# A change to a kernel

A Trainium2 kernel in raw Bass for eight cores. Each change is traced through the code before it is run; then its result is given, and at the end why.

## The inputs

From the reference program:

~~~python
D_MODEL = 1024
BATCH = 8
SEQ = 2048
DEPTH = 1
DEC_BATCH = 128
DEC_SEQ = 8
S5_WIDTH = D_MODEL // 2
S5_GROUP = 16
S5_GROUPS = S5_WIDTH // S5_GROUP
S5_STATE = 64
GM_WIDTH = D_MODEL // 2
GM_HEADS = 8
GM_HEAD_DIM = GM_WIDTH // GM_HEADS
CHUNK = 128
D_FF = ((8 * D_MODEL // 3 + 127) // 128) * 128
CONV_W = 3
IN_COLS = S5_WIDTH + 2 * GM_WIDTH + 2 * D_MODEL
EPS = 1e-6
def setup_inputs(seed: int = 0) -> dict:
    key = jax.random.key(seed)
    ks = jax.random.split(key, 40)
    f32 = jnp.float32
    def nrm(k, shape, scale):
        return jax.random.normal(k, shape, f32) * scale
    n_idx = jnp.arange(S5_STATE, dtype=f32)
    return {
        'x_prompt': nrm(ks[0], (BATCH, SEQ, D_MODEL), 1.0),
        'x_sample': nrm(ks[1], (DEC_BATCH, DEC_SEQ, D_MODEL), 1.0),
        'c_prompt': nrm(ks[2], (BATCH, D_MODEL), 1.0),
        'c_sample': nrm(ks[3], (DEC_BATCH, D_MODEL), 1.0),
        'state_ssm_re': nrm(ks[4], (DEPTH, DEC_BATCH, S5_GROUPS, S5_STATE), 0.5),
        'state_ssm_im': nrm(ks[5], (DEPTH, DEC_BATCH, S5_GROUPS, S5_STATE), 0.5),
        'state_ffn_conv': nrm(ks[6], (DEPTH, DEC_BATCH, CONV_W - 1, 2 * D_FF), 1.0),
        'norm1_g': 1.0 + nrm(ks[7], (DEPTH, D_MODEL), 0.02),
        'norm2_g': 1.0 + nrm(ks[8], (DEPTH, D_MODEL), 0.02),
        'w_ada': nrm(ks[9], (DEPTH, D_MODEL, 6 * D_MODEL), 0.3 * D_MODEL ** -0.5),
        'b_ada': nrm(ks[10], (DEPTH, 6 * D_MODEL), 0.02),
        'w_in': nrm(ks[11], (DEPTH, D_MODEL, IN_COLS), D_MODEL ** -0.5),
        's5_a_re': -0.5 + nrm(ks[12], (DEPTH, S5_GROUPS, S5_STATE), 0.01),
        's5_a_im': jnp.pi * n_idx + nrm(ks[13], (DEPTH, S5_GROUPS, S5_STATE), 0.01),
        's5_log_dt': jax.random.uniform(ks[14], (DEPTH, S5_GROUPS), f32, math.log(1e-3), math.log(1e-1)),
        's5_b_re': nrm(ks[15], (DEPTH, S5_GROUPS, S5_STATE, S5_GROUP), (2.0 * S5_GROUP) ** -0.5),
        's5_b_im': nrm(ks[16], (DEPTH, S5_GROUPS, S5_STATE, S5_GROUP), (2.0 * S5_GROUP) ** -0.5),
        's5_c_re': nrm(ks[17], (DEPTH, S5_GROUPS, S5_GROUP, S5_STATE), (2.0 * S5_STATE) ** -0.5),
        's5_c_im': nrm(ks[18], (DEPTH, S5_GROUPS, S5_GROUP, S5_STATE), (2.0 * S5_STATE) ** -0.5),
        's5_d': nrm(ks[19], (DEPTH, S5_GROUPS, S5_GROUP), 0.5),
        'w_s5_glu': nrm(ks[20], (DEPTH, S5_WIDTH, 2 * D_MODEL), S5_WIDTH ** -0.5),
        'b_s5_glu': nrm(ks[21], (DEPTH, 2 * D_MODEL), 0.02),
        'gm_ln_g': 1.0 + nrm(ks[22], (DEPTH, GM_WIDTH), 0.02),
        'gm_ln_b': nrm(ks[23], (DEPTH, GM_WIDTH), 0.02),
        'gm_w_sp': nrm(ks[24], (DEPTH, GM_HEADS, CHUNK, CHUNK), CHUNK ** -0.5),
        'gm_b_sp': 1.0 + nrm(ks[25], (DEPTH, GM_HEADS, CHUNK), 0.02),
        'w_gm_out': nrm(ks[26], (DEPTH, GM_WIDTH, D_MODEL), GM_WIDTH ** -0.5),
        'w_out': nrm(ks[27], (DEPTH, D_MODEL, D_MODEL), D_MODEL ** -0.5),
        'w_up': nrm(ks[28], (DEPTH, D_MODEL, 2 * D_FF), D_MODEL ** -0.5),
        'w_conv': nrm(ks[29], (DEPTH, CONV_W, 2 * D_FF), CONV_W ** -0.5),
        'b_conv': nrm(ks[30], (DEPTH, 2 * D_FF), 0.02),
        'w_down': nrm(ks[31], (DEPTH, D_FF, D_MODEL), D_FF ** -0.5),
        'final_g': 1.0 + nrm(ks[32], (D_MODEL,), 0.02),
    }
~~~

## The kernel

This version passes the check below. Parts that the changes do not touch are left out, as marked.

~~~python
import contextlib
import math
import numpy as np
import concourse.bass as bass
import concourse.mybir as mybir
from concourse.bass_utils import run_bass_kernel_spmd
F32 = mybir.dt.float32
BF16 = mybir.dt.bfloat16
I32 = mybir.dt.int32
AF = mybir.ActivationFunctionType
ALU = mybir.AluOpType
NCORES = 8
D = 1024
T = 2176
NT = 17
# ... lines 16 to 39 left out
def stage_front(nc, K):
    pb, pp, ident, hT, uT = K.pb, K.pp, K.ident, K.hT, K.uT
    with contextlib.ExitStack() as ph:
# ... lines 43 to 56 left out
        NX = 8
        xt = [mk("xt%d" % i, [128, D]) for i in range(NX)]
        dg = [mk("dg%d" % i, [128, 128]) for i in range(NX)]
# ... lines 60 to 108 left out
        s_x = [K.sem("a_x_slot%d" % i) for i in range(NX)]
        s_sq, s_sd, s_rc, s_dg = K.sem("a_sumsq"), K.sem("a_std"), K.sem("a_rstd"), K.sem("a_diag")
        s_tr, s_eva, s_evd, s_smp = K.sem("a_turned"), K.sem("a_hT_act"), K.sem("a_hT_dve"), K.sem("a_sample_gained")
        s_ups, s_ua = K.sem("u_psum"), K.sem("u_evict")
        def ss(t):
            return K.rs_all[:, t:t + 1]
# ... lines 115 to 118 left out
        with nc.Block() as block:
            @block.sync
            def _(e):
# ... lines 122 to 126 left out
                for ri, src in enumerate((K.cre, K.cim)):
                    for v in range(2):
                        e.dma_start(out=Cn[ri][:, :, v, :], in_=src.rearrange("(b g) h p -> (g h) b p", b=4)).then_inc(s_C, 16)
                for ri, src in enumerate((K.bre, K.bim)):
# ... lines 131 to 137 left out
                for t in range(NX):
                    e.dma_start(out=xt[t][:], in_=K.x[t * 128:(t + 1) * 128, :]).then_inc(s_x[t], 16)
# ... lines 140 to 143 left out
                for t in range(NX, NT):
                    e.wait_ge(s_tr, 8 * ((t - NX) // 4 + 1))
                    e.dma_start(out=xt[t % NX][:], in_=K.x[t * 128:(t + 1) * 128, :]).then_inc(s_x[t % NX], 16)
# ... lines 147 to 171 left out
            def _(e):
# ... lines 173 to 230 left out
                def turn(b):
                    for k in range(8):
# ... lines 233 to 237 left out
                        for tt in range(4):
# ... lines 239 to 241 left out
                            ins = e.matmul(pb[g % 3][:, tt * 128:(tt + 1) * 128], xt[t % NX][:, k * 128:(k + 1) * 128], dg[t % NX][:], start=True, stop=True)
                        ins.then_inc(s_tr, 1)
                def turn_sample():
# ... lines 245 to 247 left out
                    for k in range(8):
                        ins = e.matmul(pb[k // 4][:, (k % 4) * 128:(k % 4 + 1) * 128], xt[0][:, k * 128:(k + 1) * 128], dg[0][:], start=True, stop=True)
                        if k % 4 == 3:
                            ins.then_inc(s_tr, 1)
# ... lines 252 to 283 left out
            def _(e):
# ... lines 285 to 311 left out
                def square(t):
                    e.wait_ge(s_x[t % NX], 16 * (t // NX + 1))
                    if t:
                        e.wait_ge(s_sq, t)
                    e.activation(K.junk[:], xt[t % NX][:], AF.Square, accum_out=ss(t)).then_inc(s_sq, 1)
                def root(t):
                    e.wait_ge(s_sq, t + 1)
                    e.activation(ss(t), ss(t), AF.Sqrt, scale=1.0 / D, bias=eps[:, 0:1]).then_inc(s_sd, 1)
# ... lines 320 to 326 left out
                def evict(b):
                    for k in range(0, 8, 2):
                        g = 8 * b + k
                        e.wait_ge(s_tr, g + 1)
# ... lines 331 to 378 left out
            def _(e):
# ... lines 380 to 502 left out
                def diag(t):
                    e.wait_ge(s_sd, t + 1)
                    e.reciprocal(ss(t), ss(t)).then_inc(s_rc, 1)
                    if t >= NX:
                        e.wait_ge(s_tr, 8 * ((t - NX) // 4 + 1))
                    e.wait_ge(s_rc, t + 1)
                    e.tensor_scalar(dg[t % NX][:], ident[:], ss(t), None, ALU.mult).then_inc(s_dg, 1)
                def evict(b, k):
                    g = 8 * b + k
                    e.wait_ge(s_tr, g + 1)
# ... lines 513 to 638 left out
                for h in range(2):
                    e.wait_ge(s_tr, 33 + h)
# ... lines 641 to 651 left out
def mod_rows(nc, K, mk, tag, bada, row, wad=None):
# ... lines 653 to 679 left out
def stage_s5(nc, K):
    pb, pp, ident, uT, gy5T, fin_p = K.pb, K.pp, K.ident, K.uT, K.gy5T, K.fin_p
    K.s_wgm = K.sem("g_w_in")
    K.s_out5 = K.sem("s_states_out")
    with contextlib.ExitStack() as ph:
# ... lines 685 to 709 left out
        at = {it: n for n, it in enumerate(ring)}
        upto = [sum(kind != "mod" for kind, _ in ring[:n + 1]) for n in range(len(ring))]
        with nc.Block() as block:
            @block.sync
            def _(e):
# ... lines 715 to 728 left out
                for ri, (dst_s, dst_p) in enumerate(((K.sreo, K.pre), (K.simo, K.pim))):
# ... lines 730 to 732 left out
                for ri, dst_p in enumerate((K.pre, K.pim)):
# ... lines 734 to 960 left out
    K.mw = [[mk("%s%d" % (nm, i), [128, kc, 128], BF16) for i in range(2)] for nm, kc in (("wga", 8), ("wgb", 8), ("wz1", 4), ("wz2", 4), ("wyb", 4))]
    K.s_mw = [K.sem("m_w_slot%d" % i) for i in range(2)]
# ... lines 963 to 971 left out
    K.load_mw = load_mw
def up_weights(nc, K):
    K.NW = 4
    K.wu = [K.gyR[:, i * 2048:(i + 1) * 2048].rearrange("p (k g c) -> p k g c", k=8, g=2) for i in range(K.NW)]
    K.s_wu = [K.sem("f_wup_slot%d" % i) for i in range(K.NW)]
    def load_wu(e, n):
        i = n % 22
        e.dma_start(out=K.wu[n % K.NW][:, :, 0, :], in_=cw(K.wup[:, i * 128:(i + 1) * 128])).then_inc(K.s_wu[n % K.NW], 16)
        e.dma_start(out=K.wu[n % K.NW][:, :, 1, :], in_=cw(K.wup[:, DFF + i * 128:DFF + (i + 1) * 128])).then_inc(K.s_wu[n % K.NW], 16)
    K.load_wu = load_wu
def stage_gm_merge(nc, K):
    pb, ident, hT, ygT, wGM = K.pb, K.ident, K.hT, K.ygT, K.wGM
    gy5Tf, mergedT, bgl, regA, regB = K.gy5Tf, K.mergedT, K.bgl, K.regA, K.regB
    with contextlib.ExitStack() as ph:
        def mk(name, shape, dt=F32):
            return ph.enter_context(nc.sbuf_tensor(name, list(shape), dt))
        gu = [regA[:, o:o + 2048].rearrange("p (a c) -> p a c", a=4) for o in (5632, 7680, 0, 5632)] + [regA[:, 7680:8192].rearrange("p (a c) -> p a c", a=4)]
        vg = [regB[:, 9472:9984]] + [regA[:, 2048 + i * 512:2560 + i * 512] for i in range(7)]
        lng_bc, lnb_bc, stmp_, svt = [regB[:, 4096 + i * 512:4608 + i * 512] for i in range(4)]
        stmp = stmp_.rearrange("p (a c) -> p a c", a=4)
        WmT, WmS = [regB[:, 6144 + i * 512:6656 + i * 512].bitcast(BF16).rearrange("p (h t) -> p h t", h=8) for i in range(2)]
        bm = [regB[:, 7168 + i * 512:7680 + i * 512].rearrange("p (a t) -> p a t", a=4) for i in range(2)]
        vb = [regB[:, 8192 + i * 256:8448 + i * 256].bitcast(BF16) for i in range(4)]
        lnb_b = regB[:, 9216:9472].bitcast(BF16)
        wst = [regB[:, 4096 + i * 1024:5120 + i * 1024].rearrange("p (k c) -> p k c", k=8) for i in range(2)]
        gm_p = regB[:, 8192:9216]
        tA = [mk("tA0", [128, 512]), K.junk[:].bitcast(F32)]
        tB = [regA[:, 8704 + i * 512:9216 + i * 512] for i in range(2)]
# ... lines 1000 to 1011 left out
        wad = [regB[:, i * 2048:(i + 1) * 2048].bitcast(BF16).rearrange("p (k c) -> p k c", k=8) for i in range(2)]
# ... lines 1013 to 1034 left out
        first = {c: min(n for n, it in enumerate(items) if it[0] == c) for c in range(8)}
        last = {c: max(n for n, it in enumerate(items) if it[0] == c) for c in range(8)}
        wout_at = {8 + 4 * c: c for c in range(8)}
        mbank = [4 + t % 4 for t in range(12)] + [5, 6, 7, 5, 6]
        tiles = [list(range(4 * b, min(4 * b + 4, NT))) for b in range(5)]
        with nc.Block() as block:
# ... lines 1041 to 1100 left out
            def _(e):
# ... lines 1102 to 1133 left out
                def merge(n):
# ... lines 1135 to 1165 left out
                    e.wait_ge(s_yg, min(4 * b + 4, NT))
# ... lines 1167 to 1334 left out
                    e.wait_ge(s_zb, 2 * n + 1)
                    e.tensor_tensor(ta[:, 0:tn], ta[:, 0:tn], tb[:, 0:tn], ALU.mult).then_inc(s_zb, 1)
                    e.wait_ge(s_yb, n + 1)
                    e.wait_ge(s_sb, n + 1)
                    e.tensor_tensor(tc[:, 0:tn], pb[4][:, 0:tn], tc[:, 0:tn], ALU.mult).then_inc(s_yc, 1)
                    e.wait_ge(s_zb, 2 * n + 2)
                    e.wait_ge(s_yc, n + 1)
                    if n == 0:
                        e.wait_ge(s_yg, 12)
                        e.wait_ge(s_vb, 12)
                    elif n == first[2]:
                        e.wait_ge(s_yg, 17)
                    e.tensor_tensor(mergedT[:, c, t0:t0 + tn], ta[:, 0:tn], tc[:, 0:tn], ALU.add).then_inc(s_mg, 1)
                    if n in wout_at:
                        c = wout_at[n]
                        ms = slice(c * 128, (c + 1) * 128)
                        e.wait_ge(s_gm, 32)
                        e.wait_ge(s_wst[c % 2], 16 * (c // 2 + 1))
                        e.tensor_tensor(K.wos[:, :, ms], wst[c % 2], gm_p[:, ms].unsqueeze(1).to_broadcast([128, 8, 128]), ALU.mult).then_inc(s_wos, 1)
                e.wait_ge(s_io, 4)
                e.tensor_single_scalar(cau, ti4, 0, ALU.is_ge).then_inc(s_b, 1)
                e.tensor_single_scalar(ti2, ti2, 3, ALU.arith_shift_right).then_inc(s_b, 1)
                e.tensor_single_scalar(E8, ti3, 0, ALU.is_equal).then_inc(s_b, 1)
                e.wait_ge(s_b, 2)
                e.tensor_tensor(bm8, ti1, ti2, ALU.is_equal).then_inc(s_b, 1)
                stats(0, (0, 1))
                e.wait_ge(s_b, 4)
                for g in range(2):
                    w = pb[6 + g].rearrange("p (h t) -> p h t", t=128)
                    e.wait_ge(s_wps, g + 1)
                    e.tensor_tensor(WmT[:, 4 * g:4 * g + 4, :], w, cau.unsqueeze(1).to_broadcast([128, 4, 128]), ALU.mult).then_inc(s_wm, 1)
                    e.tensor_tensor(W8[:, 4 * g:4 * g + 4, :], w[0:8, :, 0:8], cau[0:8, 0:8].unsqueeze(1).to_broadcast([8, 4, 8]), ALU.mult).then_inc(s_wm, 1)
                for g in range(2):
                    e.wait_ge(s_wm, 2 * g + 2)
                    for j in range(4):
                        h = 4 * g + j
                        ins = e.tensor_copy(A1[:, h, :].rearrange("p (n j) -> p n j", j=8), W8[:, h, :].unsqueeze(1).to_broadcast([8, 16, 8]))
                    ins.then_inc(s_a1, 1)
                stats(0, (2, 3))
                for g in range(2):
                    e.wait_ge(s_sps, g + 1)
                    e.tensor_tensor(WmS[:, 4 * g:4 * g + 4, :], pb[6 + g].rearrange("p (h t) -> p h t", t=128), bm8.unsqueeze(1).to_broadcast([128, 4, 128]), ALU.mult).then_inc(s_WS, 1)
                e.wait_ge(s_cb, 16)
                e.tensor_copy(lnb_b, lnb_bc).then_inc(s_lb, 1)
                stats(1, (0, 1))
                e.wait_ge(s_cs, 128)
                e.wait_ge(s_bps, 1)
                e.tensor_tensor(bm[0], pb[6].rearrange("p (a t) -> p a t", t=128), bsp[:], ALU.add).then_inc(s_bm, 1)
                e.wait_ge(s_bps, 2)
                e.tensor_tensor(bm[1].rearrange("p a (n j) -> p a n j", j=8), pb[7].rearrange("p (a n j) -> p a n j", n=16, j=8),
                                bsp[:, :, 0:8].unsqueeze(2).to_broadcast([128, 4, 16, 8]), ALU.add).then_inc(s_bm, 1)
                stats(1, (2, 3))
                e.wait_ge(s_bm, 2)
                for b in range(3):
                    scalars(b)
                    gain(b)
                    stats(b + 2, (0, 1))
                    out(tiles[b])
                    stats(b + 2, (2, 3))
                scalars(3)
                scalars(4)
                gain(3)
                gain(4)
                merge(0)
                out([12, 13])
                merge(1)
                out([14, 15])
                merge(2)
                out([16])
                e.tensor_tensor(svt, vg[0], lng_bc, ALU.mult).then_inc(s_sv, 1)
                e.wait_ge(s_sv, 1)
                e.tensor_tensor(svt, svt, lnb_bc, ALU.add).then_inc(s_sv, 1)
                for n in range(3, 40):
                    merge(n)
def stage_out(nc, K):
    pb, pp, mergedT, hT = K.pb, K.pp, K.mergedT, K.hT
    with contextlib.ExitStack() as ph:
        def mk(name, shape, dt=F32):
            return ph.enter_context(nc.sbuf_tensor(name, list(shape), dt))
        NX = 4
# ... lines 1415 to 1421 stand in the diff
        s_bc = [K.s_bc2, K.sem("o_mod_bc_in1")]
        s_x = K.s_xB
        s_st = [K.sem("o_store_slot%d" % i) for i in range(NX)]
        s_v = K.sem("o_dve_step")
        s_ps, s_gx, s_x1 = K.sem("o_psum"), K.sem("o_gated"), K.sem("o_x1")
        s_sq, s_sd, s_rc = K.sem("b_sumsq"), K.sem("b_std"), K.sem("b_rstd")
        s_gn, s_h, s_tr, s_ev = K.sem("b_gained"), K.sem("b_rows"), K.sem("b_turned"), K.sem("b_hT")
        def ss(t):
            return K.rs_all[:, NT + t:NT + t + 1]
        with nc.Block() as block:
            @block.sync
            def _(e):
                for t in range(3, NX):
                    e.dma_start(out=xt[t], in_=K.x[t * 128:(t + 1) * 128, :]).then_inc(s_x[t], 16)
                for k, dst in ((2, gs), (1, sh)):
                    c0 = 2048 + k * D
                    e.dma_start(out=dst[1], in_=K.modrow[1:17, c0:c0 + D].unsqueeze(1).to_broadcast([16, 8, D])).then_inc(s_bc[1], 16)
                for t in range(NT):
                    e.wait_ge(s_x1, 2 * t + 2)
                    e.dma_start(out=K.x1d[t * 128:(t + 1) * 128, :], in_=xt[t % NX]).then_inc(s_st[t % NX], 16)
                    u = t + NX - 1
                    if t and u < NT:
                        e.wait_ge(s_st[u % NX], 16 * (u // NX))
                        e.wait_ge(s_gn, u - NX + 1)
                        e.dma_start(out=xt[u % NX], in_=K.x[u * 128:(u + 1) * 128, :]).then_inc(s_x[u % NX], 16)
                for i in range(NX):
# ... lines 1448 to 1456 stand in the diff
                    t = step
                    if t < NT:
                        w = K.wos if t < 16 else K.wo
                        for h in range(2):
                            if t >= 2:
                                e.wait_ge(s_x1 if t < 18 else s_gx, 2 * (t - 2) + h + 1)
                            for k in range(8):
                                ins = e.matmul(pb[2 * (t % 2) + h], mergedT[:, k, t * 128:(t + 1) * 128], w[:, k, h * 512:(h + 1) * 512],
                                               start=(k == 0), stop=(k == 7))
                            ins.then_inc(s_ps, 1)
                    t = step - 2
                    if t >= 0:
                        e.wait_ge(s_h, t + 1)
                        if t >= 2:
                            e.wait_ge(s_ev, t - 1)
                        for k in range(8):
                            ins = e.transpose(pb[4 + t % 2].bitcast(BF16)[:, k * 128:(k + 1) * 128], hr[t % 2][:, k * 128:(k + 1) * 128], K.identb[:])
                        ins.then_inc(s_tr, 1)
            @block.scalar
            def _(e):
                e.wait_ge(s_v, 1)
                for step in range(NT + 2):
                    t = step
                    if t < NT:
                        e.wait_ge(s_x1, 2 * t + 2)
                        if t:
                            e.wait_ge(s_sq, t)
                        e.activation(K.junk[:], xt[t % NX], AF.Square, accum_out=ss(t)).then_inc(s_sq, 1)
                        e.wait_ge(s_sq, t + 1)
                        e.activation(ss(t), ss(t), AF.Sqrt, scale=1.0 / D, bias=eps[:, 0:1]).then_inc(s_sd, 1)
                    t = step - 2
                    if t >= 0:
                        e.wait_ge(s_tr, t + 1)
                        e.copy(hT[:, :, t * 128:(t + 1) * 128], pb[4 + t % 2].bitcast(BF16).rearrange("p (k c) -> p k c", c=128)).then_inc(s_ev, 1)
            @block.vector
            def _(e):
                e.memset(eps[:], EPS).then_inc(s_v, 1)
                for step in range(NT + 1):
                    t = step
                    if t < NT:
                        x1 = xt[t % NX]
                        e.wait_ge(s_x[t % NX], 16 * (t // NX + 1))
                        for h in range(2):
                            sl = slice(h * 512, (h + 1) * 512)
                            e.wait_ge(s_ps, 2 * t + h + 1)
# ... lines 1502 to 1507 stand in the diff
                    t = step - 1
                    if t >= 0:
                        sm = int(t == 16)
                        x1 = xt[t % NX]
                        if t == 0 or t == 16:
                            e.wait_ge(s_bc[sm], 32)
# ... lines 1514 to 1528 stand in the diff
    with contextlib.ExitStack() as ph:
        def mk(name, shape, dt=F32):
            return ph.enter_context(nc.sbuf_tensor(name, list(shape), dt))
        NW, wu, s_wu = K.NW, K.wu, K.s_wu
        wdn = mk("wdn", [128, 22, D], BF16)
        aT = mk("aT", [128, 22, 1152], BF16)
        Cg = [mk("Cg%d" % i, [128, 1024]) for i in range(2)]
        Cv = [mk("Cv%d" % i, [128, 1024]) for i in range(2)]
        Sg = [mk("Sg%d" % i, [128, 17, 8]) for i in range(2)]
        Sv = [mk("Sv%d" % i, [128, 17, 8]) for i in range(2)]
        tail = mk("tail", [128, 44, 34])
        x1t = [mk("x1t%d" % i, [128, D]) for i in range(2)]
        yt = mk("yt", [128, D])
        so = [yt[0:34, 0:512], yt[0:34, 512:1024]]
        eps = mk("eps", [128, 1])
        gf = [mk("gf_bc%d" % i, [128, D]) for i in range(2)]
        fg = mk("fg_bc", [128, D])
        s_bc = K.sem("f_gates_in")
        s_wd = K.sem("f_wdn_in")
        s_past = K.sem("f_past_taps")
        s_ps = K.sem("f_up_psum")
        s_dn = K.sem("f_down_psum")
        s_tp = K.sem("f_tail_psum")
        s_tap = K.sem("f_tap2")
        s_t1 = K.sem("f_dve_inner")
        s_free = K.sem("f_unit_done")
        s_scv = K.sem("f_sample_conv")
        s_ge, s_sge = K.sem("f_gelu"), K.sem("f_sample_gelu")
        s_at = K.sem("f_aT")
        s_x1 = [K.sem("f_x1_slot%d" % i) for i in range(2)]
        s_yg = K.sem("f_y_gated")
        s_yr = K.sem("f_y_residual")
        s_sq, s_sd, s_rc, s_y = K.sem("f_sumsq"), K.sem("f_std"), K.sem("f_rstd"), K.sem("f_y")
        s_yo = [K.sem("f_y_out_slot%d" % i) for i in range(2)]
        s_co = K.sem("f_tail_rows")
        s_cout = [K.sem("f_tail_out_slot%d" % i) for i in range(2)]
        UP_A = [("up", 0, i, w) for i in range(22) for w in "gv"]
        UP_B0 = [("up", 1, 0, w) for w in "gvs"]
        UP_B = [("up", 1, i, w) for i in range(1, 22) for w in "gvs"]
        units = (UP_A + UP_B0 + [("down", t) for t in range(8)] + UP_B + [("tail", b) for b in range(6)] +
                 [("down", t) for t in range(8, 17)])
        at = {un: u for u, un in enumerate(units)}
        order = [un for un in units if un[0] == "up"]
        n_up = {un: k + 1 for k, un in enumerate(order)}
        def chunk(c, w):
            return c if w == "g" else 22 + c
        with nc.Block() as block:
            @block.gpsimd
            def _(e):
                def load_up(n):
                    part, i = divmod(n - NW, 22)
                    e.wait_ge(s_ps, n_up[("up", part, i, "v" if part == 0 else "s")])
                    K.load_wu(e, n)
                def load_wdn(piece):
                    h, kk = divmod(piece, 2)
                    e.dma_start(out=wdn[:, kk * 11:(kk + 1) * 11, h * 256:(h + 1) * 256],
                                in_=cw(K.wdn[kk * 1408:(kk + 1) * 1408, h * 256:(h + 1) * 256])).then_inc(s_wd, 16)
                def mult(part, i):
                    n = 22 * part + i
                    e.wait_ge(s_ge, n + 1)
                    e.wait_ge(s_free, at[("up", part, i, "v")] + 1)
                    if n == 22:
                        e.wait_ge(s_dn, 16)
                    m = NA if part == 0 else NB - 2
                    e.tensor_tensor(aT[:, i, 0:m], Cg[n % 2][:, 0:m], Cv[n % 2][:, 0:m], ALU.mult).then_inc(s_at, 1)
                def mult_s(i):
                    e.wait_ge(s_sge, i + 1)
                    e.tensor_tensor(aT[:, i, NB - 2:1152], Sg[i % 2][:].rearrange("p n j -> p (n j)")[:, 2:NS],
                                    Sv[i % 2][:].rearrange("p n j -> p (n j)")[:, 2:NS], ALU.mult).then_inc(s_at, 1)
                def residual(m):
                    e.wait_ge(s_x1[m % 2], 16 * (m // 2 + 1))
                    for h in range(2):
                        e.wait_ge(s_yg, 2 * m + h + 1)
                        sl = slice(h * 512, (h + 1) * 512)
                        e.tensor_tensor(x1t[m % 2][:, sl], x1t[m % 2][:, sl], yt[:, sl], ALU.add).then_inc(s_yr, 1)
                wdn_at = (2, 5, 8, 11, 13, 15, 17, 19)
                tmp = Cg[0][:, 0:704].rearrange("p (c n) -> p c n", n=16)
                p0, p1 = past[:, :, 1:17, 0], past[:, :, 1:17, 1]
                w0 = wc[:, :, 0:1].to_broadcast([128, 44, 16])
                w1 = wc[:, :, 1:2].to_broadcast([128, 44, 16])
# ... lines 1609 to 1615 left out
                for i in range(22):
                    load_up(i + NW)
                    if i in wdn_at:
                        load_wdn(wdn_at.index(i))
# ... lines 1620 to 1632 left out
            def _(e):
# ... lines 1634 to 1640 left out
                e.dma_start(out=gf[0][:], in_=K.modrow[0:1, 5120:6144].to_broadcast([128, D])).then_inc(s_bc, 16)
                e.dma_start(out=gf[1][:], in_=K.modrow[1:17, 5120:6144].unsqueeze(1).to_broadcast([16, 8, D])).then_inc(s_bc, 16)
                e.dma_start(out=fg[:], in_=K.fg.rearrange("(o n) -> o n", o=1).to_broadcast([128, D])).then_inc(s_bc, 16)
# ... lines 1644 to 1661 left out
            def _(e):
                for u, un in enumerate(units):
# ... lines 1664 to 1705 left out
            def _(e):
# ... lines 1707 to 1718 left out
                def tap_s(i):
# ... lines 1720 to 1723 left out
                    for half, S in enumerate((Sg[i % 2], Sv[i % 2])):
# ... lines 1725 to 1735 left out
                def final(m):
                    ss = K.rs_all[:, 2 * NT + m:2 * NT + m + 1]
# ... lines 1738 to 1740 left out
                    e.activation(K.junk[:], x1t[m % 2][:], AF.Square, accum_out=ss).then_inc(s_sq, 1)
                    e.wait_ge(s_sq, m + 1)
                    e.activation(ss, ss, AF.Sqrt, scale=1.0 / D, bias=eps[:, 0:1]).then_inc(s_sd, 1)
# ... lines 1744 to 1763 left out
            def _(e):
# ... lines 1765 to 1788 left out
                def conv_s(i):
# ... lines 1790 to 1798 left out
                    for half, (c, S, U) in enumerate(halves):
# ... lines 1800 to 1808 left out
                def down(m):
                    ps = pp[at[("down", m)] % 4]
                    g = gf[int(m == 16)]
                    ss = K.rs_all[:, 2 * NT + m:2 * NT + m + 1]
                    if m:
                        e.wait_ge(s_yr, 2 * m)
                    else:
                        e.wait_ge(s_bc, 48)
# ... lines 1817 to 1827 left out
                    e.reciprocal(ss, ss).then_inc(s_rc, 1)
                    e.wait_ge(s_rc, m + 1)
                    e.scalar_tensor_tensor(x1t[m % 2][:], x1t[m % 2][:], ss, fg[:], ALU.mult, ALU.mult).then_inc(s_y, 1)
# ... lines 1831 to 1857 left out
def build_program():
# ... lines 1859 to 1865 left out
    with contextlib.ExitStack() as st:
        K = Kern(nc, st)
        K.x = din("x", [T, D])
        K.c = din("c", [17, D])
        K.sre = din("sre", [16, 2048])
        K.sim = din("sim", [16, 2048])
        K.scv = din("scv", [32, 2 * DFF])
        K.g1 = din("norm1_g", [D])
        K.g2 = din("norm2_g", [D])
        K.wada = din("w_ada", [D, 6 * D])
        K.bada = din("b_ada", [6 * D])
        K.win = din("w_in", [D, 3584])
        K.are = din("s5_a_re", [32, 64])
        K.aim = din("s5_a_im", [32, 64])
        K.ldt = din("s5_log_dt", [32])
        K.bre = din("s5_b_re", [32, 64, 16])
        K.bim = din("s5_b_im", [32, 64, 16])
        K.cre = din("s5_c_re", [32, 16, 64])
        K.cim = din("s5_c_im", [32, 16, 64])
        K.sd = din("s5_d", [32, 16])
        K.wglu = din("w_s5_glu", [512, 2048])
        K.bglu = din("b_s5_glu", [2048])
        K.lng = din("gm_ln_g", [512])
        K.lnb = din("gm_ln_b", [512])
        K.wsp = din("gm_w_sp", [8, 128, 128])
        K.bsp = din("gm_b_sp", [8, 128])
        K.wgo = din("w_gm_out", [512, D])
        K.wout = din("w_out", [D, D])
        K.wup = din("w_up", [D, 2 * DFF])
        K.wcv = din("w_conv", [3, 2 * DFF])
        K.bcvd = din("b_conv", [2 * DFF])
        K.wdn = din("w_down", [DFF, D])
        K.fg = din("final_g", [D])
        K.y = dout("y", [T, D])
        K.pre = dout("p_re", [32, 64])
        K.pim = dout("p_im", [32, 64])
        K.pcv = dout("p_conv", [2, 2 * DFF])
        K.sreo = dout("s_re", [16, 2048])
        K.simo = dout("s_im", [16, 2048])
        K.scvo = dout("s_conv", [32, 2 * DFF])
        K.sv = dout("s_v", [128, 512])
        K.x1d = scratch("x1_scratch", [T, D])
        K.scr_tab = scratch("scr_tab", [128, 2, 16, 256])
        K.modrow = scratch("mod_rows", [17, 6 * D])
        K.pp = [st.enter_context(nc.psum_tensor("pp%d" % i, [128, 1024], F32)) for i in range(4)]
        K.pb = [K.pp[i // 2][:, (i % 2) * 512:(i % 2 + 1) * 512] for i in range(8)]
        K.ident = K.sb("ident", [128, 128])
        K.identb = K.sb("identb", [128, 128], BF16)
        K.pastT = K.sb("pastT", [128, 44, 17, 2])
        K.wc = K.sb("wc", [128, 44, 3])
        K.bcv = K.sb("bcv", [128, 44])
        K.bgl = K.sb("bgl", [128, 16])
        K.rs_all = K.sb("rs_all", [128, 4 * NT])
        K.junk = K.sb("junk", [128, D], BF16)
        K.hT = K.sb("hT", [128, 8, T], BF16)
        K.gyR = K.sb("gy_region", [128, 4 * NCH * 8], BF16)
        K.gy5T = K.gyR[:].rearrange("p (q c s) -> p q c s", q=4, s=8)
        K.gy5Tf = K.gyR[:].rearrange("p (q t) -> p q t", q=4)
        with contextlib.ExitStack() as mix:
# ... lines 1925 to 1950 left out
            K.regA = mk("regA", [128, 9728])
            K.regB = mk("regB", [128, 9984])
            K.mergedT = K.regA[:].bitcast(BF16)[:, 0:8 * T].rearrange("p (k t) -> p k t", k=8)
            K.xtB = [K.regB[:, i * D:(i + 1) * D] for i in range(3)]
            K.gm_s = K.regB[:, 3072:4096]
            K.sh2, K.gs2 = K.regB[:, 6144:7168], K.regB[:, 7168:8192]
# ... lines 1957 to 2007 left out
~~~

## The check

Each version is built for the chip and then run in the instruction-level simulator with its race detector on. The run must end, and the outputs must be finite and agree with the reference within bounds. A version can fail by a data race, a semaphore race, a deadlock, NaN or inf, wrong values, a read of memory that it has not written, or a refusal by the build. The simulator fills memory that was never written with NaN and refuses most reads of bytes that still belong to an earlier tile.

## Change 1, to the kernel above

~~~diff
--- before.py
+++ after.py
@@ -1415,7 +1415,7 @@
         sh = [K.sh2, K.regB[:, 4096:5120]]
         gs = [K.gs2, K.regB[:, 5120:6144]]
         xt = K.xtB + [mk("xtB3", [128, D])[:]]
-        xg = K.regA[:, 8704:9728]
+        xg = [K.regA[:, 8704:9728], K.regB[:, 8192:9216]]
         yg = K.regB[:, 8192:9216]
         hr = [mk("hrB0", [128, D], BF16)[:], K.regB[:, 9216:9728].bitcast(BF16)]
         eps = mk("eps_b", [128, 1])
@@ -1448,9 +1448,16 @@
                     e.wait_ge(s_st[i], 16 * ((NT - 1 - i) // NX + 1))
             @block.gpsimd
             def _(e):
-                for n, t in enumerate((3, 5, 8, 11)):
-                    e.wait_ge(s_x[t % NX], 16 * (t // NX + 1))
-                    K.load_wu(e, n)
+                for t in range(NT):
+                    sm = int(t == 16)
+                    if t == 0 or t == 16:
+                        e.wait_ge(s_bc[sm], 32)
+                    e.wait_ge(s_gn, t + 1)
+                    if t >= 2:
+                        e.wait_ge(s_tr, t - 1)
+                    e.tensor_tensor(hr[t % 2], xg[t % 2], sh[sm], ALU.add).then_inc(s_h, 1)
+                    if t in (0, 2, 5, 8):
+                        K.load_wu(e, (0, 2, 5, 8).index(t))
             @block.tensor
             def _(e):
                 for step in range(NT + 2):
@@ -1502,6 +1509,8 @@
                             if t < 16:
                                 e.tensor_tensor(x1[:, sl], pb[2 * (t % 2) + h], x1[:, sl], ALU.add).then_inc(s_x1, 1)
                             else:
+                                if h == 0:
+                                    e.wait_ge(s_h, 16)
                                 e.tensor_tensor(yg[:, sl], pb[2 * (t % 2) + h], K.gm_s[:, sl], ALU.mult).then_inc(s_gx, 1)
                                 e.wait_ge(s_gx, h + 1)
                                 e.tensor_tensor(x1[:, sl], yg[:, sl], x1[:, sl], ALU.add).then_inc(s_x1, 1)
@@ -1514,15 +1523,11 @@
                         e.wait_ge(s_sd, t + 1)
                         e.reciprocal(ss(t), ss(t)).then_inc(s_rc, 1)
                         e.wait_ge(s_rc, t + 1)
-                        if t:
-                            e.wait_ge(s_h, t)
+                        if t >= 2:
+                            e.wait_ge(s_h, t - 1)
                         if t == 16:
                             e.wait_ge(s_x1, 34)
-                        e.scalar_tensor_tensor(xg, x1[:], ss(t), gs[sm], ALU.mult, ALU.mult).then_inc(s_gn, 1)
-                        e.wait_ge(s_gn, t + 1)
-                        if t >= 2:
-                            e.wait_ge(s_tr, t - 1)
-                        e.tensor_tensor(hr[t % 2], xg, sh[sm], ALU.add).then_inc(s_h, 1)
+                        e.scalar_tensor_tensor(xg[t % 2], x1[:], ss(t), gs[sm], ALU.mult, ALU.mult).then_inc(s_gn, 1)
 NA, NB, NS = 1024, 1020, 136
 def stage_ffn(nc, K):
     pp, ident, h2T, wc, bcv, past = K.pp, K.ident, K.hT, K.wc, K.bcv, K.pastT
~~~

### Trace

1. The hunks in order.
 - `xg` becomes a list: `regA[8704:9728]` and `regB[8192:9216]`. `yg` keeps `regB[8192:9216]`.
 - The gpsimd body in `stage_out` becomes a loop over all 17 tiles. It waits on `s_bc`, `s_gn` and `s_tr`, adds `sh[sm]` to `xg[t % 2]` into `hr[t % 2]`, increments `s_h`, and calls `load_wu` at t = 0, 2, 5, 8.
 - The vector body gains `e.wait_ge(s_h, 16)` before the first `yg` write of tile 16.
 - The vector gain drops its own add, writes `xg[t % 2]`, and waits `s_h >= t - 1` from t = 2 on.

2. Hunk one: do the two buffers overlap anything live? `mergedT` is 8 * 2176 = 17408 bf16 elements, or 8704 fp32 columns of `regA`, so `xg[0]` starts where it ends. In `regB` the live ranges are:
 - `xtB` at 0 to 3072 and `gm_s` at 3072 to 4096;
 - `sh[1]` at 4096 to 5120 and `gs[1]` at 5120 to 6144;
 - `sh2` at 6144 to 7168 and `gs2` at 7168 to 8192;
 - `hr[1]` at 9216 to 9728.
 
 Columns 8192 to 9216 therefore meet only `yg`, which is the alias that the third hunk guards. No memory is added.

3. Hunk two, operands. `e.tensor_tensor(hr[t % 2], xg[t % 2], sh[sm], ALU.add)` takes two fp32 inputs and a bf16 output, all in SBUF. The Trainium skill forbids GPSIMD only PSUM here, so the operands are legal. All operands start at partition 0 and each Q7 core stays in its own partitions. `sh[sm]` arrives by DMA, and gpsimd waits `s_bc[sm] >= 32` at t = 0 and t = 16, the same count that vector uses for both loads.

4. Hunk two, ordering of `hr` and `xg`. For t = 0 gpsimd waits `s_gn >= 1`, set by the vector gain of tile 0. For t = 2 it waits `s_tr >= 1`, so the transposes of tile 0 have read `hr[0]`. For t = 7 it waits `s_gn >= 8` and `s_tr >= 6`, so tile 5 has left `hr[1]`. The tensor queue waits `s_h >= t + 1` before it transposes tile t. Both sides of `hr` close.

5. Hunk two, `load_wu`. Calls carry n = 0, 1, 2, 3 after tiles 0, 2, 5, 8, into the four slots of `K.wu` in `gyR`. The old waits on `s_x` were only pacing within this block; the new issue points lie behind `s_gn`, inside the same block. Each slot has its own semaphore and receives its two loads once here. Nothing printed in `stage_out` reads `gyR`. This place closes.

6. Hunk four, reuse of `xg`. Vector gain for t = 2 waits `s_h >= 1`: the add of tile 0 is done before `xg[0]` is rewritten. At t = 9 it waits `s_h >= 8`, covering tile 7 in `xg[1]`. The vector's removed waits on `s_gn` and `s_tr` went with the add and now stand on gpsimd. The refill of `xt` on sync still waits `s_gn >= u - NX + 1`, which the gain alone satisfies because the gain is the last vector read of `xt`. No cycle up to here.

7. Hunk three: can `s_h` reach 16 when vector waits for it? The loop is `for step in range(NT + 1)`. The first half takes `t = step`, and the second half takes `t = step - 1` and performs the gain.
 - Step 0: residual of tile 0; no gain.
 - Step 1: residual of tile 1, then the gain of tile 0, so `s_gn` = 1.
 - Step 8: residual of tile 8, then the gain of tile 7, so `s_gn` = 8.
 - Step 15: residual of tile 15, then the gain of tile 14, so `s_gn` = 15.
 - Step 16: the first half is tile 16, takes the `else`, and at h = 0 meets `e.wait_ge(s_h, 16)`.

8. The value of `s_h` at that point. Its one increment is the gpsimd add, one per tile. The add of tile 15 is the sixteenth, and it stands behind `e.wait_ge(s_gn, t + 1)` with t = 15, that is `s_gn >= 16`. `s_gn` goes from 15 to 16 only at the vector gain of tile 15. That gain stands in the second half of step 16, after the wait in the same vector instruction stream. So `s_h` stops at 15, gpsimd stands at `s_gn >= 16`, and vector stands at `s_h >= 16`.

9. Could another engine release either side? `s_h` is created in this stage as `"b_rows"` and every printed increment of it is the gpsimd add. `s_gn` is `"b_gained"`, incremented only by the gain. Tensor only waits on `s_h`, and at step 17 it wants 16 for tile 15, so it is stuck too. Scalar stops at `s_x1 >= 34` for tile 16, and sync at the same count. The cycle is closed on every schedule.

10. Does anything fail earlier? Through step 15 the accesses examined in steps 4 to 6 are ordered. The `yg` alias is touched only after the blocked wait. The gain of t = 2 to 14 waits at most `s_h >= 13`, which gpsimd can supply from gains already issued. Matmuls for tile 16 wait `s_x1 >= 29` and 30, already met after tile 14, so vector does arrive at the blocking wait rather than stopping before it.

11. Weighing: buffers, operands and the earlier handshakes hold. The certain fault is the wait `s_h >= 16` placed before the gain that makes the sixteenth add possible. The forecast is a hang at step 16 of the vector loop, between vector and gpsimd, independent of timing.

Verdict before the run: it deadlocks (chance of passing: 2 in 100).

### Result

The version deadlocked.

~~~text
DeadlockException: Deadlock detected!
simulate(): machine quiescent with 5 timeline(s) still parked — deadlock:
  Core 0: DVE waits for PL, PL waits for DVE.
  Core 0: DVE is stuck at I-7106 (EventSemaphore, just before kernel.py:1514): b_rows (Sem214) is 15 and must be >= 16. PL I-6349 (TensorTensor, kernel.py:1458) would add 1, but comes 2 instructions after I-6347, where PL is stuck; 1 more instruction would add to it.
  Core 0: PL is stuck at I-6347 (EventSemaphore, just before kernel.py:1458): b_gained (Sem213) is 15 and must be >= 16. DVE I-7118 (TensorScalarPtr, kernel.py:1530) would add 1, but comes 12 instructions after I-7106, where DVE is stuck; 1 more instruction would add to it.
  Core 0: SP is stuck at I-6287 (EventSemaphore, just before kernel.py:1441): o_x1 (Sem209) is 32 and must be >= 34. DVE I-7109 (TensorTensor, kernel.py:1516) would add 1, but comes 3 instructions after I-7106, where DVE is stuck; 1 more instruction would add to it.
  Core 0: PE is stuck at I-6806 (EventSemaphore, just before kernel.py:1480): b_rows (Sem214) is 15 and must be >= 16. PL I-6349 (TensorTensor, kernel.py:1458) would add 1, but comes 2 instructions after I-6347, where PL is stuck; 1 more instruction would add to it.
  Core 0: ACT is stuck at I-6936 (EventSemaphore, just before kernel.py:1491): o_x1 (Sem209) is 32 and must be >= 34. DVE I-7109 (TensorTensor, kernel.py:1516) would add 1, but comes 3 instructions after I-7106, where DVE is stuck; 1 more instruction would add to it.
~~~

## Trying a fix

Step 8 found it: DVE's wait for b_rows (Sem214) >= 16 finds 15, because PL's sixteenth add needs b_gained (Sem213) 16 from DVE's later gain. Since yg aliases xg[1], last read by tile 13's add, the repair needs s_h >= 14, and tile 15's gain must follow yg's reads.

~~~diff
--- before.py
+++ after.py
@@ -1511,5 +1511,5 @@
                             else:
                                 if h == 0:
-                                    e.wait_ge(s_h, 16)
+                                    e.wait_ge(s_h, 14)
                                 e.tensor_tensor(yg[:, sl], pb[2 * (t % 2) + h], K.gm_s[:, sl], ALU.mult).then_inc(s_gx, 1)
                                 e.wait_ge(s_gx, h + 1)
@@ -1526,5 +1526,5 @@
                         if t >= 2:
                             e.wait_ge(s_h, t - 1)
-                        if t == 16:
+                        if t >= 15:
                             e.wait_ge(s_x1, 34)
                         e.scalar_tensor_tensor(xg[t % 2], x1[:], ss(t), gs[sm], ALU.mult, ALU.mult).then_inc(s_gn, 1)
~~~

Count 14 means tile 13's add has read xg[1]; its gain was issued in step 14, so vector's wait can end. At tile 15's gain, both increments that bring s_x1 to 34 already stand earlier in step 16, so the widened wait adds no cycle and orders yg's reads before the overwrite. The remaining risk is a fault in this stage's tail or in left-out lines, which the deadlock hid; it looks small. Chance of passing: 91 in 100.

The patched version passed the check.

The pass confirms that count 14 ends the cycle with the gpsimd add and both `xg` buffers kept; the patched version was not run on a chip. It cures the fault. The widened `s_x1` wait was not run alone, so its need is not proven. No other printed place needs mending.

## Why change 1 failed

The deciding rule comes from the code: a wait must not precede, on its own queue, an instruction that the awaited increment depends on. Before the change, the gain and the add both stood on the vector queue, so each `s_h` wait on that queue asked for an add issued earlier in the same stream, and `yg` shared no columns with `xg`. A chip would hang too, since the Trainium skill's page "Debugging Trainium Hangs" lists unsatisfiable waits as a cause; that was not run.

The trace in hindsight. The real cause was reached. Steps 7 and 8 decided it, and they hold. Step 9's stops on tensor, scalar and sync are also confirmed.

Step 3 leaned on vector's count of 32 for `s_bc`, because the loads behind `K.s_bc2` are left out. The run reaching step 16 shows that the wait was met for tile 0. The patched version keeps the gpsimd loop and the two-buffer handshake of steps 4 to 6, and it passed the check. No second fault was named.

To carry over. When work moves to another engine in a software-pipelined loop and a new wait guards a reused buffer, find which loop step issues the producer of the last required count. Check that every instruction on the waiting engine's own queue that this producer depends on, directly or through other engines, stands before the wait.
